# A change to a kernel

A Trainium2 kernel in Tile. Each change is traced through the code before it is run; then its result is given, and at the end why.

## The inputs

From the reference program:

~~~python
D_MODEL = 2048
BATCH = 1
SEQ = 512
DEPTH = 1
DEC_BATCH = 8
DEC_SEQ = 16
PAST_LEN = 512
CHUNK = 64
QBLOCK = 128
HEAD_DIM = 128
SB_HEADS = 6
BAND_HEADS = 6
MEM_HEADS = 4
SB_WIDTH = SB_HEADS * HEAD_DIM
BAND_WIDTH = BAND_HEADS * HEAD_DIM
MEM_WIDTH = MEM_HEADS * HEAD_DIM
N_MEM = 256
BAND_LEFT_CHUNKS = 8
BAND_ROWS = BAND_LEFT_CHUNKS * CHUNK
MAX_REL = 256
IN_WIDTH = 4 * SB_WIDTH + 4 * BAND_WIDTH + 2 * MEM_WIDTH + 3 * D_MODEL
RMS_EPS = 1e-6
NEG_INF = -1e30
kernel_name = "sandwich_gated_stickbreak_chunkband_stream_step"
_drawn_inputs = setup_inputs
def setup_inputs(seed: int = 0) -> dict:
    key = jax.random.key(seed)
    ks = jax.random.split(key, 24)
    nrm = lambda k, shape, scale: jax.random.normal(k, shape, jnp.float32) * scale
    band_rows = min(BAND_ROWS, PAST_LEN)
    return {
        'x_prompt': nrm(ks[0], (BATCH, SEQ, D_MODEL), 1.0),
        'x_sample': nrm(ks[1], (DEC_BATCH, DEC_SEQ, D_MODEL), 1.0),
        'cache_sb_k': nrm(ks[2], (DEPTH, DEC_BATCH, PAST_LEN, SB_HEADS, HEAD_DIM), 1.0),
        'cache_sb_v': nrm(ks[3], (DEPTH, DEC_BATCH, PAST_LEN, SB_HEADS, HEAD_DIM), 1.0),
        'cache_band_k': nrm(ks[4], (DEPTH, DEC_BATCH, band_rows, BAND_HEADS, HEAD_DIM), 1.0),
        'cache_band_v': nrm(ks[5], (DEPTH, DEC_BATCH, band_rows, BAND_HEADS, HEAD_DIM), 1.0),
        'cache_mem_k': nrm(ks[6], (DEPTH, DEC_BATCH, N_MEM, MEM_HEADS, HEAD_DIM), 1.0),
        'cache_mem_v': nrm(ks[7], (DEPTH, DEC_BATCH, N_MEM, MEM_HEADS, HEAD_DIM), 1.0),
        'mem_prompt': nrm(ks[8], (BATCH, N_MEM, D_MODEL), 1.0),
        'g_pre': 1.0 + nrm(ks[9], (DEPTH, D_MODEL), 0.02),
        'w_in': nrm(ks[10], (DEPTH, D_MODEL, IN_WIDTH), D_MODEL ** -0.5),
        'rel_bias': nrm(ks[11], (DEPTH, BAND_HEADS, 2 * MAX_REL + 1), 0.1),
        'g_mem': 1.0 + nrm(ks[12], (DEPTH, D_MODEL), 0.02),
        'w_mem_kv': nrm(ks[13], (DEPTH, D_MODEL, 2 * MEM_WIDTH), D_MODEL ** -0.5),
        'w_up_sb': nrm(ks[14], (DEPTH, SB_WIDTH, D_MODEL), SB_WIDTH ** -0.5),
        'w_up_band': nrm(ks[15], (DEPTH, BAND_WIDTH, D_MODEL), BAND_WIDTH ** -0.5),
        'w_up_mem': nrm(ks[16], (DEPTH, MEM_WIDTH, D_MODEL), MEM_WIDTH ** -0.5),
        'w_out': nrm(ks[17], (DEPTH, D_MODEL, D_MODEL), D_MODEL ** -0.5),
        'g_post': 1.0 + nrm(ks[18], (DEPTH, D_MODEL), 0.02),
    }
def setup_inputs(seed=0):
    import zlib
    import numpy as np
    out = dict(_drawn_inputs(seed))
    spreads = {}
    factors = {'rel_bias': 4.855, 'g_mem': 2.902, 'g_post': 4.021}
    for name, (base, spread) in spreads.items():
        noise = np.random.default_rng([zlib.crc32(name.encode()), seed]).standard_normal(out[name].shape)
        drawn = base * np.exp(spread * noise) if base else spread * noise
        out[name] = __import__('jax').numpy.asarray(drawn.astype(out[name].dtype))
    for name, factor in factors.items():
        out[name] = (out[name] * factor).astype(out[name].dtype)
    return out
~~~

## The kernel

This version passes the check below. Parts that the changes do not touch are left out, as marked.

~~~python
from contextlib import ExitStack
import concourse.bass as bass
import concourse.tile as tile
from concourse import mybir
from concourse.masks import make_identity
from concourse._compat import with_exitstack
F32 = mybir.dt.float32
F32R = mybir.dt.float32r
AF = mybir.ActivationFunctionType
ALU = mybir.AluOpType
AX = mybir.AxisListType
PSUM = bass.MemoryType.PSUM
DRAM = bass.MemoryType.DRAM
P = 128
D = 2048
KB = D // P
KH = KB // 2
TP = 512
NB = 8
TS = 16
NT = TP + NB * TS
HF = NT // 2
PAST = 512
NMEM = 256
REL = 256
EXT = 656
EPS = 1e-6
NEG = -1e30
SCALE = 128.0 ** -0.5
B = dict(wr=3, wh=4, wl=4, kc=2, kt=4, vc=8, b=2, e=2, raw=1, q=1, k=1, v=1, wt=1)
LATE = 4
FIRST = 4
C_SB, C_BD, C_MM, C_GATE = 0, 3072, 6144, 7168
# ... lines 34 to 41 left out
):
    nc = tc.nc
    PE, ACT, DVE, POOL, SP = nc.tensor, nc.scalar, nc.vector, nc.gpsimd, nc.sync
    KQ = SP
# ... lines 46 to 48 left out
    pw = ctx.enter_context(tc.tile_pool(name="pw", bufs=2))
    const = ctx.enter_context(tc.tile_pool(name="const", bufs=1))
    xs = ExitStack()
    xpool = xs.enter_context(tc.tile_pool(name="xpool", bufs=1, side="right"))
    dpool = ctx.enter_context(tc.tile_pool(name="dpool", bufs=1, space=DRAM))
    ident = const.tile([P, P], F32, name="ident")
    make_identity(nc, ident)
    msb = const.tile([P, P], F32, name="msb")
    nsb = const.tile([P, P], F32, name="nsb")
    xq = [[None, None], [None, None]]
    for i, j in ((0, 0), (1, 0), (0, 1), (1, 1)):
        xq[i][j] = tuple(xpool.tile([P, KH, HF], F32R, name=f"x{n}{i}{j}") for n in "hl")
    rext_d = dpool.tile([6, EXT], F32, name="rext_d")
    kv_d = dpool.tile([NMEM, 1024], F32, name="kv_d")
    osg_d = [dpool.tile([P, NT], F32, name=f"osg_d{i}") for i in range(16)]
    b12_d = dpool.tile([P, KH, HF], F32, name="b12_d")
    raw_d = [[dpool.tile([P, NT], F32, name=f"raw_d{n}_{h}") for h in range(6)] for n in range(4)]
    sig_d = [dpool.tile([P, NT], F32, name=f"sig_d{i}") for i in range(3 * KB)]
    def rows_of(prompt, sample, t):
        return prompt[t * P:(t + 1) * P] if t < 4 else sample
    def by_stream(ap):
        return ap.rearrange("p (a j i) -> p j a i", a=2, i=TS)
    def by_group(ap):
        return ap.rearrange("p (j a i) -> p j a i", a=2, i=TS)
    def split(hi, lo, src):
        ACT.copy(hi, src)
        DVE.tensor_tensor(lo, src, hi.bitcast(F32), op=ALU.subtract)
    class Slab:
        def __init__(self, tiles, step):
            self.tiles, self.step = tiles, step
        def __getitem__(self, at):
            return self.tiles[at[1] // self.step][:, at[1] % self.step]
    def parts_of(srcs, pool=None, bufs=None):
        hs, ls = [], []
        for src in srcs:
            shape = list(src.shape)
            wh = (pool or pw).tile(shape, F32R, tag="wh", name="wh", bufs=bufs or B["wh"])
            wl = (pool or pw).tile(shape, F32R, tag="wl", name="wl", bufs=bufs or B["wl"])
            split(wh, wl, src)
            hs.append(wh)
            ls.append(wl)
        step = srcs[0].shape[1]
        return Slab(hs, step), Slab(ls, step)
    def load_w(src, shape, pool=None, bufs=None):
        raw = pw.tile(shape, F32, tag="wr", name="wr", bufs=B["wr"])
        SP.dma_start(raw, src)
        step = 512 // shape[2]
        return parts_of([raw[:, k:min(k + step, shape[1])] for k in range(0, shape[1], step)], pool, bufs)
    def rms_scale(ss, pool, tag):
        t = pool.tile([P, 4], F32, tag=tag, name=tag)
        v, s, r, q = (t[:, i:i + 1] for i in range(4))
        DVE.tensor_scalar(v, ss, 1.0 / D, EPS, op0=ALU.mult, op1=ALU.add)
        ACT.activation(s, v, AF.Sqrt)
        DVE.reciprocal(r, s)
        DVE.tensor_tensor(q, r, r, op=ALU.mult)
        DVE.tensor_tensor(q, q, v, op=ALU.mult)
        DVE.tensor_scalar(q, q, -0.5, 1.5, op0=ALU.mult, op1=ALU.add)
        DVE.tensor_tensor(r, r, q, op=ALU.mult)
        return r
    def last_on(engine):
        return next(i for i in reversed(nc.cur_bb.bb.instructions) if i.engine == engine.engine)
    last_mm, back = None, False
    psx = ExitStack()
    ps_acc = psx.enter_context(tc.tile_pool(name="ps_acc", bufs=2, space=PSUM))
    ps_a = psx.enter_context(tc.tile_pool(name="ps_a", bufs=4, space=PSUM))
    def bank(name, own=False):
        return ps_a.tile([P, 512], F32, tag="ps" if own else "pa", name=name, bufs=1 if own else 3)
    def mm3(out, ah, al, bh, bl, start, stop):
        PE.matmul(out, ah, bh, start=start, stop=False)
        PE.matmul(out, ah, bl, start=False, stop=False)
        PE.matmul(out, al, bh, start=False, stop=stop)
    def proj(w, col, kn, src, acc, half=8, back=False):
        starts = range(0, kn, half)
        for i0, k0 in enumerate(reversed(starts) if back else starts):
            n = min(half, kn - k0)
            wh, wl = load_w(w[k0 * P:(k0 + n) * P, col:col + P].rearrange("(k p) c -> p k c", p=P), [P, n, P])
            for k in range(n):
                bh, bl = src(k0 + k)
                first, last = i0 == 0 and k == 0, i0 == len(starts) - 1 and k == n - 1
                for a, b, f, l in ((wh, bh, True, False), (wh, bl, False, False), (wl, bh, False, True)):
                    for s in range(2):
                        PE.matmul(acc[:, s, :HF], a[:, k], b[s],
                                  start=first and f, stop=last and l)
    def x_proj(col, acc):
        nonlocal last_mm, back
        with tc.issue_after(last_mm or last_on(PE)):
            proj(w_in, col, KB, x_src, acc, back=back)
        last_mm, back = last_on(PE), False
    def x_src(k):
        h, l = ([xq[k // KH][j][n][:, k % KH] for j in range(2)] for n in range(2))
        return h, l
    def new_acc():
        return ps_acc.tile([P, 2, 512], F32, tag="acc", name="acc")
    def halves(t):
        return t.rearrange("p (s n) -> p s n", s=2)
    with ExitStack() as m0:
        pm = m0.enter_context(tc.tile_pool(name="pm", bufs=1))
        rb = pm.tile([6, 2 * REL + 1], F32, name="rb")
        rext = pm.tile([6, EXT], F32, name="rext")
        def sumsq(xr):
            junk = pm.tile([P, D], F32, tag="junk", name="junk")
            ss = pm.tile([P, 1], F32, tag="ss", name="ss", bufs=2)
            ACT.activation(junk, xr, AF.Square, accum_out=ss)
            return ss
        def raw_rows():
            return pm.tile([P, D], F32, tag="xr", name="xr", bufs=4)
        gm = pm.tile([KB, P], F32, name="gm")
        SP.dma_start(gm, g_mem.rearrange("l (k p) -> (l k) p", p=P))
        grow = pm.tile([1, D], F32, name="grow")
        SP.dma_start(grow, g_pre[0:1, :])
        ones = pm.tile([1, P], F32, name="ones")
        POOL.memset(ones, 1.0)
        mem = [raw_rows() for _ in range(2)]
        def load_mem(q):
            for t in range(2):
                SP.dma_start(mem[t][:, q * 512:(q + 1) * 512], mem_prompt[0, t * P:(t + 1) * P, q * 512:(q + 1) * 512])
# ... lines 165 to 167 left out
        gT = pm.tile([P, KB], F32, name="gT")
        DVE.tensor_copy(gT, tp[:, :KB])
        mh = pm.tile([P, KB, NMEM], F32R, name="mh")
        ml = pm.tile([P, KB, NMEM], F32R, name="ml")
        def mem_blocks(k0):
            tp = bank("tp", k0 % 8 == 6).rearrange("p (k n) -> p k n", k=2)
            for kk in range(2):
                k = k0 + kk
                for t in range(2):
                    PE.transpose(tp[:, kk, t * P:(t + 1) * P], mem[t][:, k * P:(k + 1) * P], ident)
                g = gT[:, k:k + 1]
                ACT.activation(mh[:, k], tp[:, kk], AF.Copy, scale=g)
                DVE.scalar_tensor_tensor(ml[:, k], tp[:, kk], g, mh[:, k].bitcast(F32),
                                         op0=ALU.mult, op1=ALU.subtract)
        mtmp = pm.tile([P, P], F32, name="mtmp")
        POOL.memset(mtmp, 1.0)
        POOL.affine_select(mtmp, mtmp, pattern=[[-TS, NB], [-1, TS]], compare_op=ALU.is_gt,
                           fill=0.0, base=0, channel_multiplier=1)
        POOL.affine_select(mtmp, mtmp, pattern=[[TS, NB], [0, TS]], compare_op=ALU.is_ge,
                           fill=0.0, base=TS - 1, channel_multiplier=-1)
# ... lines 188 to 190 left out
        gbx = pm.tile([P, D], F32, name="gbx")
        mr = []
        def mem_rms():
            for t in range(2):
                mr.append(rms_scale(sumsq(mem[t]), pm, f"rsm{t}"))
        xrs = []
        def load_x(t):
            xrs.append(raw_rows())
            SP.dma_start(xrs[t], rows_of(x_p, x_s, t))
# ... lines 200 to 214 left out
        def load_bias():
            SP.dma_start(rb, rel_bias[0])
            DVE.tensor_copy(rext[:, 0:384], rb[:, 129:513])
            DVE.tensor_copy(rext[:, 384:EXT], rb[:, 512:513].to_broadcast([6, EXT - 384]))
            POOL.dma_start(rext_d, rext)
        extra = {}
        def spread_g():
            for n in range(4):
                t = bank("gb", n == 3)
                PE.matmul(t, ones, grow[:, n * 512:(n + 1) * 512], start=True, stop=True)
                ACT.copy(gbx[:, n * 512:(n + 1) * 512], t)
        for at, f in (*((0, lambda q=q: load_mem(q)) for q in range(1, 4)), (2, spread_g),
                      *((at, lambda t=t: load_x(t)) for t, at in enumerate((4, 5, 7, 8, 9))), (6, mem_rms),
                      *((at, lambda t=t: norm_x(t)) for t, at in enumerate((5, 6, 8, 9, 10))), (15, load_bias)):
            extra.setdefault(at, []).append(f)
        for cb in range(2):
            acc = new_acc()
# ... lines 232 to 243 left out
            kv = pm.tile([P, 2, 512], F32, tag="kv", name="kv")
# ... lines 245 to 248 left out
    stg = ctx.enter_context(tc.tile_pool(name="stg", bufs=3))
    def zero_padded(nkb):
        qm = pa.tile([P, 4, 64], F32, name=f"qm{nkb}")
        wTm = pa.tile([P, nkb, 4, 64], F32, name="wTm")
        for t in (qm, wTm):
            POOL.memset(t, 0.0)
        return qm, wTm
    def masked(t, lead):
        ap = t[:, 0, 0, 0:TS] if lead else t[:, 0, 0:TS]
        part = list(ap.ap[0])
        n = (lead or 1) * 4
        return bass.AP(tensor=ap.tensor, offset=ap.offset, ap=[part, [64, n], [48, 2], [1, TS]])
    def ext_ap(h, off, dims):
        t = rext_d[h:h + 1, off:off + 1]
        return bass.AP(tensor=t.tensor, offset=t.offset, ap=dims)
    def ins_of(x):
        return x.ins if hasattr(x, "ins") else x
    def interleave(*gens):
        gens = list(gens)
        while gens:
            for g in list(gens):
                try:
                    next(g)
                except StopIteration:
                    gens.remove(g)
    def loaded(n, h):
        t = pa.tile([P, NT], F32, tag=f"l{n}", name=f"l{n}")
        SP.dma_start(t, raw_d[n][h])
        return t
    def transposed(col, n, raw):
        if raw is not None:
            return loaded(n, raw)
        acc = new_acc()
        x_proj(col, acc)
        t = pa.tile([P, NT], F32, tag=f"l{n}", name=f"l{n}")
        ACT.copy(halves(t), acc[:, :, :HF])
        return t
    def head_q(col, need_new=True, raw=None):
        t = transposed(col, 0, raw)
        qs = t[:, TP:]
        qh = pa.tile([P, TP], F32R, tag="qh", name="qh", bufs=B["q"])
        ql = pa.tile([P, TP], F32R, tag="ql", name="ql", bufs=B["q"])
        split(qh, ql, t[:, :TP])
        qr = None
        if need_new:
            qr = pa.tile([P, P], F32, tag="qr", name="qr")
            ACT.copy(by_group(qr), by_stream(qs))
        DVE.tensor_copy(masked(qm, 0), by_stream(qs))
        return qh, ql, qr
    def natural_new(src, outs, name):
        new = pa.tile([P, P], F32, tag=name, name=name)
        t1 = bank("t1")
        PE.transpose(t1[:, :P], src[:, TP:], ident)
        ACT.copy(new, t1[:, :P])
        POOL.dma_start(outs, new)
        return new
    def head_k(col, outp, outs, raw):
        kr = transposed(col, 1, raw)
        kh = pa.tile([P, TP], F32R, tag="kh", name="kh", bufs=B["k"])
        kl = pa.tile([P, TP], F32R, tag="kl", name="kl", bufs=B["k"])
        split(kh, kl, kr[:, :TP])
        nat = pa.tile([P, TP], F32, tag="nat", name="natk")
        DVE.transpose(nat, kr[:, :TP])
        for a in range(4):
            KQ.dma_start(outp[:, 32 * a:32 * a + 32].rearrange("(c i) j -> i c j", i=32),
                         nat[32 * a:32 * a + 32].rearrange("p (c j) -> p c j", j=32))
        natural_new(kr, outs, "kn")
        kn = pa.tile([P, P], F32, tag="knT", name="knT")
        ACT.copy(kn, kr[:, TP:])
        return kn, kh, kl
    def head_v(col, outp, outs, raw):
        vt = transposed(col, 2, raw)
        nat = pa.tile([P, 4, P], F32, tag="nat", name="nat")
        t0 = bank("t0")
        for t in range(4):
            PE.transpose(t0[:, t * P:(t + 1) * P], vt[:, t * P:(t + 1) * P], ident)
        DVE.tensor_copy(nat, t0.rearrange("p (t n) -> p t n", t=4))
        POOL.dma_start(outp.rearrange("(t p) e -> p t e", p=P), nat)
        vn = natural_new(vt, outs, "vn")
        vh = pa.tile([P, 4, P], F32R, tag="vh", name="vh", bufs=B["v"])
        vl = pa.tile([P, 4, P], F32R, tag="vl", name="vl", bufs=B["v"])
        split(vh, vl, nat)
        return vn, vh, vl
    def head_g(col, raw=None):
        sg = stg.tile([P, NT], F32, tag="sig", name="sg")
        if raw is not None:
            SP.dma_start(sg, raw_d[3][raw])
            return sg
        acc = new_acc()
        x_proj(col, acc)
        ACT.activation(halves(sg), acc[:, :, :HF], AF.Sigmoid)
        DVE.tensor_tensor(halves(sg), acc[:, :, :HF], halves(sg), op=ALU.mult)
        return sg
    def w_tiles():
        return (pa.tile([P, 1024], F32R, tag="wth", name="wth", bufs=B["wt"]), pa.tile([P, 1024], F32R, tag="wtl", name="wtl", bufs=B["wt"]))
    def causal_prompt(q, k, v, sg, kind, strip):
        qh, ql, kh, kl, vh, vl = *q, *k, *v
        for pair in (1, 0):
            nkb = 2 * pair + 2
            wth, wtl = (t.rearrange("p (k n) -> p k n", n=256) for t in w_tiles())
            POOL.memset(wth[:, nkb - 1, 0:P].bitcast(F32), 0.0)
            POOL.memset(wtl[:, nkb - 1, 0:P].bitcast(F32), 0.0)
            for ql_ in (1, 0):
                qb = 2 * pair + ql_
                nk = (qb + 1) * P
                n = max(256, nk)
                c = slice(qb * P, (qb + 1) * P)
                s = bank("s")
                mm3(s[:, :n], qh[:, c], ql[:, c], kh[:, :n], kl[:, :n], True, True)
                b = pa.tile([P, NT], F32, tag="b", name="b", bufs=B["b"])
                if kind == "sb":
                    e = pa.tile([P, NT], F32, tag="e", name="e", bufs=B["e"])
                    ACT.activation(b[:, :nk], s[:, :nk], AF.Sigmoid, scale=SCALE)
                    ACT.activation(e[:, :nk], s[:, :nk], AF.Sigmoid, scale=-SCALE)
                    for t, f in ((b, 0.0), (e, 1.0)):
                        POOL.affine_select(t[:, nk - P:nk], t[:, nk - P:nk], pattern=[[-1, P]],
                                           compare_op=ALU.is_gt, fill=f, base=0, channel_multiplier=1)
                    stick(b, e, nk)
                else:
                    DVE.scalar_tensor_tensor(b[:, :nk], s[:, :nk], SCALE, strip[:, 0:nk][:, ::-1],
                                             op0=ALU.mult, op1=ALU.add)
                    softmax(b[:, :nk], b[:, :nk])
                yield
                tp = bank("tp")
                for kb in range(qb + 1):
                    PE.transpose(tp[:, kb * P:(kb + 1) * P], b[:, kb * P:(kb + 1) * P], ident)
                cc = slice(ql_ * P, (ql_ + 1) * P)
                split(wth[:, :qb + 1, cc], wtl[:, :qb + 1, cc], tp[:, :nk].rearrange("p (k n) -> p k n", n=P))
                yield
            o = bank("o")
            for kb in range(nkb):
                mm3(o[:, :256], vh[:, kb], vl[:, kb], wth[:, kb], wtl[:, kb], kb == 0, kb == nkb - 1)
            c = slice(pair * 256, pair * 256 + 256)
            DVE.tensor_tensor(sg[:, c], o[:, :256], sg[:, c], op=ALU.mult)
            yield
    def stick(b, e, n):
        DVE.tensor_tensor_scan(e[:, 0:n][:, ::-1], e[:, 0:n][:, ::-1], e[:, 0:n][:, ::-1], 1.0,
                               op0=ALU.mult, op1=ALU.bypass)
        DVE.tensor_tensor(b[:, 0:n - 1], b[:, 0:n - 1], e[:, 1:n], op=ALU.mult)
    def softmax(p, s, scale=1.0):
        t = pa.tile([P, 3], F32, tag="sm", name="sm", bufs=4)
        DVE.tensor_reduce(t[:, 0:1], s, op=ALU.max, axis=AX.X, negate=True)
        if scale != 1.0:
            DVE.tensor_scalar(t[:, 0:1], t[:, 0:1], scale, None, op0=ALU.mult)
        ACT.activation(p, s, AF.Exp, bias=t[:, 0:1], scale=scale, accum_out=t[:, 1:2])
        DVE.reciprocal(t[:, 2:3], t[:, 1:2])
        DVE.tensor_scalar(p, p, t[:, 2:3], None, op0=ALU.mult)
    def mem_prompt_att(q, k, v, sg):
        qh, ql, kh, kl, vh, vl = *q, *k, *v
        wth, wtl = (t.rearrange("p (k n) -> p k n", n=512) for t in w_tiles())
        for qb in range(4):
            c = slice(qb * P, (qb + 1) * P)
            s = bank("s")
            mm3(s[:, :NMEM], qh[:, c], ql[:, c], kh, kl, True, True)
            b = pa.tile([P, NT], F32, tag="b", name="b", bufs=B["b"])[:, :NMEM]
            softmax(b, s[:, :NMEM], SCALE)
            yield
            tp = bank("tp")
            for kb in range(2):
                PE.transpose(tp[:, kb * P:(kb + 1) * P], b[:, kb * P:(kb + 1) * P], ident)
            split(wth[:, :, c], wtl[:, :, c], tp[:, :NMEM].rearrange("p (k n) -> p k n", n=P))
            yield
        o = bank("o")
        for kb in range(2):
            mm3(o, vh[:, kb], vl[:, kb], wth[:, kb], wtl[:, kb], kb == 0, kb == 1)
        DVE.tensor_tensor(sg[:, :TP], o, sg[:, :TP], op=ALU.mult)
    def sample_att(ck, cv, qr, kr, vn, sg, kind, strips):
        nkb = ck.shape[1] // P
        nc_ = nkb * P
        new = kind != "mm"
        vcs = {}
        def load_v(b):
            t = pa.tile([P, 4, P], F32, tag="vc", name="vc", bufs=B["vc"])[:, :nkb]
            SP.dma_start(t, cv[b].rearrange("(k p) e -> p k e", p=P))
            return t
        def load_k(b):
            t = pa.tile([P, 32, 32], F32, tag="kc", name="kc", bufs=B["kc"])[:, :2 * nc_ // 32]
            for a in range(4):
                SP.dma_start(t[32 * a:32 * a + 32],
                             ck[b:b + 2, :, 32 * a:32 * a + 32].rearrange("b (c j) i -> j (b c) i", j=32))
            return t.rearrange("p c i -> p (c i)")
        s = bank("s", True)
        for par in range(2):
            kts = []
            for j in range(0, 4, 2):
                kc = load_k(4 * par + j)
                for h in range(2):
                    kt = pa.tile([P, TP], F32, tag="kt", name="kt", bufs=B["kt"])[:, :nc_]
                    DVE.transpose(kt, kc[:, h * nc_:(h + 1) * nc_])
                    kts.append(kt)
                    yield
            def score(j):
                return PE.matmul(s[32 * j:32 * j + 32, :nc_], qm[:, j, par * 32:par * 32 + 32], kts[j],
                                 start=par == 0, stop=par == 1, tile_position=(0, 32 * j))
            with tc.issue_after(ins_of(score(3))):
                for j in range(3):
                    score(j)
            yield
        at = "b" if kind == "sb" else "e"
        b = pa.tile([P, NT], F32, tag=at, name=at, bufs=B[at])[:, :NT if new else nc_]
        if new:
            s2 = bank("s2")
            PE.matmul(s2[:, :P], qr, kr, start=True, stop=True)
        if kind == "sb":
            e = pa.tile([P, NT], F32, tag="e", name="e", bufs=B["e"])
            for src, c in ((s, slice(0, TP)), (s2[:, :P], slice(TP, NT))):
                ACT.activation(b[:, c], src, AF.Sigmoid, scale=SCALE)
                ACT.activation(e[:, c], src, AF.Sigmoid, scale=-SCALE)
            POOL.tensor_tensor(b[:, TP:], b[:, TP:], msb, op=ALU.mult)
            DVE.tensor_tensor(e[:, TP:], e[:, TP:], nsb, op=ALU.max)
            stick(b, e, NT)
        elif kind == "bd":
            for src, c, st in ((s, slice(0, TP), strips[0]), (s2[:, :P], slice(TP, NT), strips[1])):
                DVE.scalar_tensor_tensor(b[:, c], src, SCALE, st[:, ::-1], op0=ALU.mult, op1=ALU.add)
            softmax(b, b)
        else:
            softmax(b[:, :nc_], s[:, :nc_], SCALE)
        yield
        for b_ in range(NB):
            vcs[b_] = load_v(b_)
        tp = bank("tp")
        for kb in range(nkb):
            PE.transpose(tp[:, kb * P:(kb + 1) * P], b[:, kb * P:(kb + 1) * P], ident)
        ACT.copy(masked(wTm, nkb), tp[:, :nc_].rearrange("p (j a i) -> p j a i", a=2, i=TS))
        o = bank("o")
        if new:
            t2 = bank("t2")
            PE.transpose(t2[:, :P], b[:, TP:], ident)
            wn = pa.tile([P, P], F32, tag="wn", name="wn")
            DVE.tensor_copy(wn, t2[:, :P])
        yield
        steps = [(par, kb) for par in range(2) for kb in range(nkb)]
        if new:
            steps = ["new"] + steps
        for i, st in enumerate(steps):
            for j in range(4):
                if st == "new":
                    l, r = wn[:, 32 * j:32 * j + 32], vn
                else:
                    par, kb = st
                    l, r = wTm[:, kb, j, par * 32:par * 32 + 32], vcs[4 * par + j][:, kb]
                PE.matmul(o[32 * j:32 * j + 32, :P], l, r, start=i == 0, stop=i == len(steps) - 1,
                          tile_position=(0, 32 * j))
        on = pa.tile([P, P], F32, tag="on", name="on")
        ACT.copy(on, o[:, :P])
        yield
        t3 = bank("t3")
        PE.transpose(t3[:, :P], on, ident)
        sv = by_stream(sg[:, TP:])
        DVE.tensor_tensor(sv, by_group(t3[:, :P]), sv, op=ALU.mult)
    def spill(osg, i):
        POOL.dma_start(osg_d[i], osg)
    def tokens(t):
        return t.rearrange("l b t h e -> (l b t) h e")
    def causal_head(i):
        kind, h, c0 = ("sb", i, C_SB) if i < 6 else ("bd", i - 6, C_BD)
        ck, cv = ((cache_sb_k, cache_sb_v), (cache_band_k, cache_band_v))[i // 6]
        kp, vp, ks, vs = ((sbk_p, sbv_p, sbk_s, sbv_s), (bdk_p, bdv_p, bdk_s, bdv_s))[i // 6]
        strip, strips = None, None
        if kind == "bd":
            strip = pa.tile([P, 512], F32, tag="strip", name="strip")
            SP.dma_start(strip, ext_ap(h, 0, [[1, P], [1, 512]]))
            st1 = pa.tile([P, 512], F32, tag="st1", name="st1")
            for bb in range(NB):
                SP.dma_start(st1[bb * TS:(bb + 1) * TS], ext_ap(h, 128, [[1, TS], [1, 512]]))
            st2 = pa.tile([P, P], F32, tag="st2", name="st2")
            st3 = pa.tile([P, P], F32, tag="st3", name="st3")
            for bb in range(NB):
                SP.dma_start(st3[bb * TS:(bb + 1) * TS], ext_ap(h, 112, [[1, TS], [0, NB], [1, TS]]))
            with tc.issue_after(last_on(POOL)):
                POOL.memset(strip[0:64, 0:64], NEG)
                for base, cm, step in ((TS - P, 1, TS), (P - 1, -1, -TS)):
                    POOL.affine_select(st3, st3, pattern=[[step, NB], [0, TS]], compare_op=ALU.is_ge,
                                       fill=NEG, base=base, channel_multiplier=cm)
                POOL.tensor_copy(st2.rearrange("p (a j i) -> p a j i", a=2, i=TS),
                                 st3.rearrange("p (j a i) -> p a j i", a=2, i=TS))
            strips = (st1, st2)
        raw = h if kind == "bd" else None
        sg = head_g(c0 + 2304 + h * P, raw)
        vn, vh, vl = head_v(c0 + 1536 + h * P, tokens(vp)[:, h], tokens(vs)[:, h], raw)
        qh, ql, qr = head_q(c0 + h * P, True, raw)
        kr, kh, kl = head_k(c0 + 768 + h * P, tokens(kp)[:, h], tokens(ks)[:, h], raw)
        interleave(
            causal_prompt((qh, ql), (kh, kl), (vh, vl), sg, kind, strip),
            sample_att(ck[0, :, :, h], cv[0, :, :, h], qr, kr, vn, sg, kind, strips))
        spill(sg, i)
    def mem_head(h):
        vn = pa.tile([P, 4, P], F32, tag="nat", name="vnm")[:, :2]
        kn = pa.tile([P, NT], F32, tag="l1", name="knm")[:, :NMEM].rearrange("p (t e) -> p t e", t=2)
        for t, o in ((kn, 0), (vn, 512)):
            SP.dma_start(t, kv_d[:, o + h * P:o + (h + 1) * P].rearrange("(t p) e -> p t e", p=P))
        vh = pa.tile([P, 4, P], F32R, tag="vh", name="vh", bufs=B["v"])[:, :2]
        vl = pa.tile([P, 4, P], F32R, tag="vl", name="vl", bufs=B["v"])[:, :2]
        split(vh, vl, vn)
        qh, ql, _ = head_q(C_MM + h * P, need_new=False)
        sg = head_g(C_MM + 512 + h * P)
        tp = bank("tp")
        for t in range(2):
            PE.transpose(tp[:, t * P:(t + 1) * P], kn[:, t], ident)
        kh = pa.tile([P, TP], F32R, tag="kh", name="kh", bufs=B["k"])[:, :NMEM]
        kl = pa.tile([P, TP], F32R, tag="kl", name="kl", bufs=B["k"])[:, :NMEM]
        split(kh, kl, tp[:, :NMEM])
        interleave(
            mem_prompt_att((qh, ql), (kh, kl), (vh, vl), sg),
            sample_att(cache_mem_k[0, :, :, h], cache_mem_v[0, :, :, h], None, None, None, sg, "mm", None))
        spill(sg, 12 + h)
    b11, b12, b21, b22 = xq[0][0], xq[0][1], xq[1][0], xq[1][1]
    gs = ExitStack()
    tpool = gs.enter_context(tc.tile_pool(name="tpool", bufs=1, reuse_waits="tile"))
    def operand(n, pool):
        return tuple(pool.tile([P, KH, HF], F32R, name=f"t{c}{n}") for c in "hl")
    def put_sig(i, sig):
        ACT.dma_start(sig_d[i], sig)
    def gate(i):
        acc = new_acc()
        x_proj(C_GATE + i * P, acc)
        sig = stg.tile([P, NT], F32, tag="sig", name="sig")
        ACT.activation(halves(sig), acc[:, :, :HF], AF.Sigmoid)
        put_sig(i, sig)
    t2, t1 = operand(2, tpool), operand(1, tpool)
    tpool2 = gs.enter_context(tc.tile_pool(name="tpool2", bufs=1, reuse_waits="tile"))
    t3, t4 = b12, operand(4, tpool2)
    sw = gs.enter_context(tc.tile_pool(name="sw", bufs=1, reuse_waits="tile"))
    def staged(slab):
        if slab:
            return sw.tile([P, 2, HF], F32, tag="wr2", name="r3", bufs=B["wr"])
        return sw.tile([P, 2, HF], F32, tag="rx", name="rx")
    def sums(k):
        r2, r1, r4 = (sw.tile([P, 2, HF], F32, tag="ws", name="rs", bufs=3) for _ in range(3))
        r3 = staged(k < 6)
        ks = slice(k, k + 2)
        for eng, t, q in ((DVE, r1, b11), (POOL, r2, b22), (DVE, r3, b12), (POOL, r4, b21)):
            eng.tensor_tensor(t, q[0][:, ks].bitcast(F32), q[1][:, ks].bitcast(F32), op=ALU.add)
        POOL.dma_start(b12_d[:, ks], r3)
        for eng, t, x, y in ((POOL, r1, r3, r1), (POOL, r3, r2, r3), (POOL, r2, r2, r1), (DVE, r4, r4, r2)):
            eng.tensor_tensor(t, x, y, op=ALU.subtract)
        for t, r in ((t1, r1), (t2, r2), (t4, r4)):
            split(t[0][:, ks], t[1][:, ks], r)
        return lambda: split(t3[0][:, ks], t3[1][:, ks], r3)
    third = []
    for i in range(FIRST):
        gate(i)
        third.append(sums(2 * i))
    def load_quads(col, places=(0, 1, 0, 1)):
        raws = []
        for h in range(2):
            for c in range(2):
                pool, n = ((pw, "wr"), (sw, "wr2"))[places[2 * h + c]]
                t = pool.tile([P, 4, 2 * P], F32, tag=n, name=n, bufs=B["wr"])
                r = (h * KH + c * 4) * P
                SP.dma_start(t, w_in[r:r + 4 * P, col:col + 2 * P].rearrange("(k p) c -> p k c", p=P))
                raws.append(t)
        return [[[raws[2 * h + c][:, :, b * P:(b + 1) * P] for c in range(2)] for h in range(2)] for b in range(2)]
    def pieces(t):
        return [t[:, 4 * c:4 * c + 4] for c in range(2)]
    def block_pair(col, put, first=False, last=False):
        (a11, a12), (a21, a22) = load_quads(col, (0, 0, 0, 1) if first else (0, 1, 0, 1))
        def comb(eng, a, b, op):
            t = sw.tile([P, KH, P], F32, tag="ws", name="ws", bufs=3)
            for c, o in enumerate(pieces(t)):
                eng.tensor_tensor(o, a[c], b[c], op=op)
            return pieces(t)
        def product(bank_, w, x, first):
            wh, wl = parts_of(w)
            for k in range(KH):
                for n, (a, b) in enumerate(((wh, x[0]), (wh, x[1]), (wl, x[0]))):
                    PE.matmul(bank_, a[:, k], b[:, k], start=first and k == 0 and n == 0, stop=k == KH - 1 and n == 2,
                              skip_group_check=not first)
        def half(own=False):
            return bank("q", own)[:, :HF]
        o0, o1 = (stg.tile([P, NT], F32, tag="sig", name="sig") for _ in range(2))
        lo, hi = slice(0, HF), slice(HF, NT)
        def add(t, q):
            DVE.tensor_tensor(t, t, q, op=ALU.add)
# ... lines 623 to 627 left out
        ACT.copy(o0[:, lo], qa)
        product(qb, a12, b21, True)
        add(o0[:, lo], qb)
        if first:
            for f in third:
                f()
        product(qa, s2, t2, False)
        ACT.copy(o0[:, hi], qa)
        if last:
            product(qa, s3, t3, False)
            ACT.copy(o1[:, hi], qa)
            for k in range(0, KH, 2):
                r = staged(k % 4 == 0)
                SP.dma_start(r, b12_d[:, k:k + 2])
                split(b12[0][:, k:k + 2], b12[1][:, k:k + 2], r)
        qc = half()
        product(qc, s1, t1, True)
        if last:
            add(o1[:, hi], qc)
        else:
            ACT.copy(o1[:, hi], qc)
        s4 = s2
        for a, b in zip(a12, s2):
            POOL.tensor_tensor(b, a, b, op=ALU.subtract)
        if not last:
            product(qa, s3, t3, False)
            add(o1[:, hi], qa)
        product(qc, s4, b22, False)
        add(o0[:, hi], qc)
        put(0, o0, None)
        product(qa, a22, t4, False)
        put(1, o1, qa)
    def put_gate(i):
        def put(n, t, q):
            if q is None:
                ACT.activation(t, t, AF.Sigmoid)
            else:
                ACT.activation(t[:, HF:], t[:, HF:], AF.Sigmoid)
                ACT.activation(t[:, :HF], q, AF.Sigmoid)
            put_sig(i + n, t)
        return put
    def put_raw(n, h):
        def put(b, t, q):
            if q is not None:
                ACT.copy(t[:, :HF], q)
            if n == 3:
                u = sw.tile([P, NT], F32, tag="sl", name="sl")
                ACT.activation(u, t, AF.Sigmoid)
                POOL.tensor_tensor(u, u, t, op=ALU.mult)
                t = u
            POOL.dma_start(raw_d[n][h + b], t)
        return put
    pairs = [(C_BD + 768 * n + h * P, put_raw(n, h)) for n in range(4) for h in range(0, 6, 2)]
    pairs += [(C_GATE + i * P, put_gate(i)) for i in range(FIRST, 3 * KB, 2)]
    for n, (col, put) in enumerate(pairs):
        block_pair(col, put, n == 0, n == len(pairs) - 1)
    gs.close()
    back = True
    with tc.tile_pool(name="att", bufs=1, reuse_waits="tile") as pa:
        qm, wTm = zero_padded(4)
        for h in (0, 6, 1, 12, 7, 2, 8, 3, 13, 9, 4, 5, 14, 10, 15, 11):
            if h < 12:
                causal_head(h)
            else:
                mem_head(h - 12)
    xs.close()
    br = ExitStack()
    po = br.enter_context(tc.tile_pool(name="osgp", bufs=6, side="right", reuse_waits="tile"))
    pm = br.enter_context(tc.tile_pool(name="mraw", bufs=1, side="right", reuse_waits="tile"))
    merged = pm.tile([P, KB, NT], F32, name="merged")
    branches = ((w_up_sb, 6, 0, 0), (w_up_mem, 4, 12, 2 * KB), (w_up_band, 6, 6, KB))
    parts, mark = {}, None
    def load_o(i):
        r = po.tile([P, NT], F32, tag="or", name="or", bufs=2)
        SP.dma_start(r, osg_d[i])
        hh = po.tile([P, NT], F32R, tag="oh", name="oh")
        ll = po.tile([P, NT], F32R, tag="ol", name="ol")
        split(hh, ll, r)
        return hh, ll
    def o_src(k):
        return [[t[:, j * HF:(j + 1) * HF] for j in range(2)] for t in parts[k]]
    def up(i):
# ... lines 710 to 712 left out
        if j == 0:
            for h in range(nh):
                parts[h] = load_o(i0 + h)
                if i == 0:
                    mark = last_on(SP)
        acc = new_acc()
        with tc.issue_after(mark if i > 1 else last_mm):
            proj(w_up[0], j * P, nh, o_src, acc)
        sig = po.tile([P, NT], F32, tag="sig", name="sig", bufs=3)
        with tc.issue_after(mark):
            SP.dma_start(sig, sig_d[g0 + j])
        if i < KB:
            DVE.tensor_tensor(halves(merged[:, j]), acc[:, :, :HF], halves(sig), op=ALU.mult)
        else:
            DVE.tensor_tensor(halves(sig), acc[:, :, :HF], halves(sig), op=ALU.mult)
            POOL.tensor_tensor(merged[:, j], merged[:, j], sig, op=ALU.add)
    for i in range(3 * KB):
        up(i)
    gparts = [None] * KB
    early = ExitStack()
    for at, ks in ((ctx, range(KH, KB, 2)), (early, range(0, KH, 2))):
        pool = at.enter_context(tc.tile_pool(name=f"gpool{ks[0]}", bufs=1, reuse_waits="tile"))
        for k in ks:
            t = [pool.tile([P, 2, NT], F32R, name=f"g{c}{k}") for c in "hl"]
            gparts[k:k + 2] = [[u[:, n] for u in t] for n in range(2)]
    for j in range(KB):
        split(*gparts[j], merged[:, j])
    br.close()
    psx.close()
    py = ctx.enter_context(tc.tile_pool(name="py", bufs=1, side="right", reuse_waits="tile"))
    ps_y = ctx.enter_context(tc.tile_pool(name="ps_y", bufs=8, space=PSUM, reuse_waits="tile"))
    gpb = py.tile([P, D], F32, name="gpb")
    SP.dma_start(gpb, g_post[0:1, :].to_broadcast([P, D]))
    POOL.tensor_scalar(gpb, gpb, -0.5, None, op0=ALU.mult)
    yt = [py.tile([P, D], F32, name=f"yt{t}") for t in range(5)]
    ssq = py.tile([P, 5, 4], F32, name="ssq")
    part = py.tile([P, 5], F32, name="part")
    for cb in range(4):
        cs = slice(cb * 512, (cb + 1) * 512)
        accs = [ps_y.tile([P, 512], F32, tag="ya", name="ya") for _ in range(5)]
        def w_slab(k0, *where):
            return load_w(w_o[k0 * P:(k0 + 2) * P, cs].rearrange("(k p) c -> p k c", p=P), [P, 2, 512], *where)
        def mm(t, k0, wh, wl):
            c = slice(t * P, (t + 1) * P)
            for kk in range(2):
                k = k0 + kk
                gh, gl = (g[:, c] for g in gparts[k])
                mm3(accs[t], gh, gl, wh[:, kk], wl[:, kk], k == 0, k == KB - 1)
        def square(t):
            sq = py.tile([P, 512], F32, tag="sq2", name="sq2", bufs=1)
            ACT.activation(sq, accs[t], AF.Square, scale=D ** -0.5, accum_out=ssq[:, t, cb:cb + 1])
        def scale(t):
            DVE.tensor_tensor(yt[t][:, cs], accs[t], gpb[:, cs], op=ALU.mult)
# ... lines 766 to 776 left out
        px = ctx.enter_context(tc.tile_pool(name="px", bufs=1, reuse_waits="tile"))
        slabs = [(k0, *w_slab(k0, py, 2 * LATE)) for k0 in range(KB - 2 * late, KB, 2)]
        xres = []
        for t in (4, 0, 1, 2, 3):
            x = px.tile([P, D], F32, name=f"xres{t}")
# ... lines 782 to 785 left out
        for t, x in zip((4, 0, 1, 2, 3), xres):
# ... lines 787 to 790 left out
            n = py.tile([P, 4], F32, tag="n", name="n", bufs=2)
# ... lines 792 to 803 left out
_INS = ['x_prompt', 'x_sample', 'cache_sb_k', 'cache_sb_v', 'cache_band_k', 'cache_band_v',
        'cache_mem_k', 'cache_mem_v', 'mem_prompt', 'g_pre', 'w_in', 'rel_bias', 'g_mem',
        'w_mem_kv', 'w_up_sb', 'w_up_band', 'w_up_mem', 'w_out', 'g_post']
_OUTS = [(1, 512, 2048), (8, 16, 2048)] + [(1, 1, 512, 6, 128)] * 4 + [(1, 1, 256, 4, 128)] * 2 \
    + [(1, 8, 16, 6, 128)] * 4
def kernel(**inputs):
# ... lines 810 to 814 left out
    for name in _INS:
        a = np.ascontiguousarray(inputs[name])
        arrays[f"in_{name}_dram"] = a
        args.append(nc.dram_tensor(f"in_{name}_dram", a.shape, mybir.dt.from_np(a.dtype), kind="ExternalInput").ap())
    for i, shape in enumerate(_OUTS):
        args.append(nc.dram_tensor(f"out_{i}_dram", shape, F32, kind="ExternalOutput").ap())
# ... lines 821 to 825 left out
~~~

## The check

Each version is built for the chip and then run in the instruction-level simulator with its race detector on. The run must end, and the outputs must be finite and agree with the reference within bounds. A version can fail by a data race, a semaphore race, a deadlock, NaN or inf, wrong values, a read of memory that it has not written, or a refusal by the build. The simulator fills memory that was never written with NaN and refuses most reads of bytes that still belong to an earlier tile. Tile gives a tile its slot at its first write; tiles of one tag take their slots in the order in which the code first writes them, while other ready work may be reordered; a deadlock over slots is found when the kernel is built. The race detector takes semaphore waits and drains, with what follows from them, as order. Queue order serves between TensorE's matmuls and transposes, except in the row-tile case below; on another engine it does not order a compute instruction's write after an earlier compute instruction's read, whatever the distance. It also counts as data races, when nothing orders them, two engines on one PSUM bank and 32-partition quadrant, reads included; two matmuls from different row tiles of one tiling mode into one bank and quadrant; and two Pool instructions in which different Q7 cores both read or both write the same 16 partitions, the cores being counted from each operand's start partition. A wait on an engine's compute instruction covers its earlier compute instructions. Most reads of SBUF or PSUM bytes last written under another tensor's name are refused, padding included.

## Change 1, to the kernel above

~~~diff
--- before.py
+++ after.py
@@ -283,52 +283,6 @@
         t = pa.tile([P, NT], F32, tag=f"l{n}", name=f"l{n}")
         ACT.copy(halves(t), acc[:, :, :HF])
         return t
-    def head_q(col, need_new=True, raw=None):
-        t = transposed(col, 0, raw)
-        qs = t[:, TP:]
-        qh = pa.tile([P, TP], F32R, tag="qh", name="qh", bufs=B["q"])
-        ql = pa.tile([P, TP], F32R, tag="ql", name="ql", bufs=B["q"])
-        split(qh, ql, t[:, :TP])
-        qr = None
-        if need_new:
-            qr = pa.tile([P, P], F32, tag="qr", name="qr")
-            ACT.copy(by_group(qr), by_stream(qs))
-        DVE.tensor_copy(masked(qm, 0), by_stream(qs))
-        return qh, ql, qr
-    def natural_new(src, outs, name):
-        new = pa.tile([P, P], F32, tag=name, name=name)
-        t1 = bank("t1")
-        PE.transpose(t1[:, :P], src[:, TP:], ident)
-        ACT.copy(new, t1[:, :P])
-        POOL.dma_start(outs, new)
-        return new
-    def head_k(col, outp, outs, raw):
-        kr = transposed(col, 1, raw)
-        kh = pa.tile([P, TP], F32R, tag="kh", name="kh", bufs=B["k"])
-        kl = pa.tile([P, TP], F32R, tag="kl", name="kl", bufs=B["k"])
-        split(kh, kl, kr[:, :TP])
-        nat = pa.tile([P, TP], F32, tag="nat", name="natk")
-        DVE.transpose(nat, kr[:, :TP])
-        for a in range(4):
-            KQ.dma_start(outp[:, 32 * a:32 * a + 32].rearrange("(c i) j -> i c j", i=32),
-                         nat[32 * a:32 * a + 32].rearrange("p (c j) -> p c j", j=32))
-        natural_new(kr, outs, "kn")
-        kn = pa.tile([P, P], F32, tag="knT", name="knT")
-        ACT.copy(kn, kr[:, TP:])
-        return kn, kh, kl
-    def head_v(col, outp, outs, raw):
-        vt = transposed(col, 2, raw)
-        nat = pa.tile([P, 4, P], F32, tag="nat", name="nat")
-        t0 = bank("t0")
-        for t in range(4):
-            PE.transpose(t0[:, t * P:(t + 1) * P], vt[:, t * P:(t + 1) * P], ident)
-        DVE.tensor_copy(nat, t0.rearrange("p (t n) -> p t n", t=4))
-        POOL.dma_start(outp.rearrange("(t p) e -> p t e", p=P), nat)
-        vn = natural_new(vt, outs, "vn")
-        vh = pa.tile([P, 4, P], F32R, tag="vh", name="vh", bufs=B["v"])
-        vl = pa.tile([P, 4, P], F32R, tag="vl", name="vl", bufs=B["v"])
-        split(vh, vl, nat)
-        return vn, vh, vl
     def head_g(col, raw=None):
         sg = stg.tile([P, NT], F32, tag="sig", name="sg")
         if raw is not None:
@@ -339,6 +293,29 @@
         ACT.activation(halves(sg), acc[:, :, :HF], AF.Sigmoid)
         DVE.tensor_tensor(halves(sg), acc[:, :, :HF], halves(sg), op=ALU.mult)
         return sg
+    def split_q(t, need_new=True):
+        qh = pa.tile([P, TP], F32R, tag="qh", name="qh")
+        ql = pa.tile([P, TP], F32R, tag="ql", name="ql")
+        split(qh, ql, t[:, :TP])
+        qr = None
+        if need_new:
+            qr = pa.tile([P, P], F32, tag="qr", name="qr")
+            ACT.copy(by_group(qr), by_stream(t[:, TP:]))
+        DVE.tensor_copy(masked(qm, 0), by_stream(t[:, TP:]))
+        return qh, ql, qr
+    def natural_new(src, outs, name):
+        new = pa.tile([P, P], F32, tag=name, name=name, bufs=2)
+        t1 = bank("t1")
+        PE.transpose(t1[:, :P], src[:, TP:], ident)
+        ACT.copy(new, t1[:, :P])
+        POOL.dma_start(outs, new)
+        return new
+    def split_v(nat):
+        vh = pa.tile([P, 4, P], F32R, tag="vh", name="vh")
+        vl = pa.tile([P, 4, P], F32R, tag="vl", name="vl")
+        n = nat.shape[1]
+        split(vh[:, :n], vl[:, :n], nat)
+        return vh, vl
     def w_tiles():
         return (pa.tile([P, 1024], F32R, tag="wth", name="wth", bufs=B["wt"]), pa.tile([P, 1024], F32R, tag="wtl", name="wtl", bufs=B["wt"]))
     def causal_prompt(q, k, v, sg, kind, strip):
@@ -412,15 +389,10 @@
         for kb in range(2):
             mm3(o, vh[:, kb], vl[:, kb], wth[:, kb], wtl[:, kb], kb == 0, kb == 1)
         DVE.tensor_tensor(sg[:, :TP], o, sg[:, :TP], op=ALU.mult)
-    def sample_att(ck, cv, qr, kr, vn, sg, kind, strips):
+    def sample_score(ck, qr, kr, kind, strips, left):
         nkb = ck.shape[1] // P
         nc_ = nkb * P
         new = kind != "mm"
-        vcs = {}
-        def load_v(b):
-            t = pa.tile([P, 4, P], F32, tag="vc", name="vc", bufs=B["vc"])[:, :nkb]
-            SP.dma_start(t, cv[b].rearrange("(k p) e -> p k e", p=P))
-            return t
         def load_k(b):
             t = pa.tile([P, 32, 32], F32, tag="kc", name="kc", bufs=B["kc"])[:, :2 * nc_ // 32]
             for a in range(4):
@@ -463,9 +435,16 @@
             softmax(b, b)
         else:
             softmax(b[:, :nc_], s[:, :nc_], SCALE)
-        yield
+        left.append(b)
+    def sample_out(cv, vn, sg, left, head):
+        nkb = cv.shape[1] // P
+        nc_ = nkb * P
+        new = vn is not None
+        b, vcs = left[0], []
         for b_ in range(NB):
-            vcs[b_] = load_v(b_)
+            t = pa.tile([P, 4, P], F32, tag="vc", name="vc", bufs=B["vc"])[:, :nkb]
+            SP.dma_start(t, cv[b_].rearrange("(k p) e -> p k e", p=P))
+            vcs.append(t)
         tp = bank("tp")
         for kb in range(nkb):
             PE.transpose(tp[:, kb * P:(kb + 1) * P], b[:, kb * P:(kb + 1) * P], ident)
@@ -496,14 +475,13 @@
         PE.transpose(t3[:, :P], on, ident)
         sv = by_stream(sg[:, TP:])
         DVE.tensor_tensor(sv, by_group(t3[:, :P]), sv, op=ALU.mult)
-    def spill(osg, i):
-        POOL.dma_start(osg_d[i], osg)
+        POOL.dma_start(osg_d[head], sg)
     def tokens(t):
         return t.rearrange("l b t h e -> (l b t) h e")
     def causal_head(i):
         kind, h, c0 = ("sb", i, C_SB) if i < 6 else ("bd", i - 6, C_BD)
         ck, cv = ((cache_sb_k, cache_sb_v), (cache_band_k, cache_band_v))[i // 6]
-        kp, vp, ks, vs = ((sbk_p, sbv_p, sbk_s, sbv_s), (bdk_p, bdv_p, bdk_s, bdv_s))[i // 6]
+        kp, vp, ks, vs = (tokens(t)[:, h] for t in ((sbk_p, sbv_p, sbk_s, sbv_s), (bdk_p, bdv_p, bdk_s, bdv_s))[i // 6])
         strip, strips = None, None
         if kind == "bd":
             strip = pa.tile([P, 512], F32, tag="strip", name="strip")
@@ -525,33 +503,52 @@
             strips = (st1, st2)
         raw = h if kind == "bd" else None
         sg = head_g(c0 + 2304 + h * P, raw)
-        vn, vh, vl = head_v(c0 + 1536 + h * P, tokens(vp)[:, h], tokens(vs)[:, h], raw)
-        qh, ql, qr = head_q(c0 + h * P, True, raw)
-        kr, kh, kl = head_k(c0 + 768 + h * P, tokens(kp)[:, h], tokens(ks)[:, h], raw)
-        interleave(
-            causal_prompt((qh, ql), (kh, kl), (vh, vl), sg, kind, strip),
-            sample_att(ck[0, :, :, h], cv[0, :, :, h], qr, kr, vn, sg, kind, strips))
-        spill(sg, i)
+        vt = transposed(c0 + 1536 + h * P, 2, raw)
+        nat = pa.tile([P, 4, P], F32, tag="nat", name="nat")
+        t0 = bank("t0")
+        for t in range(4):
+            PE.transpose(t0[:, t * P:(t + 1) * P], vt[:, t * P:(t + 1) * P], ident)
+        DVE.tensor_copy(nat, t0.rearrange("p (t n) -> p t n", t=4))
+        POOL.dma_start(vp.rearrange("(t p) e -> p t e", p=P), nat)
+        vn = natural_new(vt, vs, "vn")
+        qt = transposed(c0 + h * P, 0, raw)
+        kt = transposed(c0 + 768 + h * P, 1, raw)
+        v = split_v(nat)
+        qh, ql, qr = split_q(qt)
+        kh = pa.tile([P, TP], F32R, tag="kh", name="kh")
+        kl = pa.tile([P, TP], F32R, tag="kl", name="kl")
+        split(kh, kl, kt[:, :TP])
+        nat = pa.tile([P, TP], F32, tag="nat", name="natk")
+        DVE.transpose(nat, kt[:, :TP])
+        for a in range(4):
+            SP.dma_start(kp[:, 32 * a:32 * a + 32].rearrange("(c i) j -> i c j", i=32),
+                         nat[32 * a:32 * a + 32].rearrange("p (c j) -> p c j", j=32))
+        natural_new(kt, ks, "kn")
+        kn = pa.tile([P, P], F32, tag="knT", name="knT")
+        ACT.copy(kn, kt[:, TP:])
+        left = []
+        return (causal_prompt((qh, ql), (kh, kl), v, sg, kind, strip),
+                sample_score(ck[0, :, :, h], qr, kn, kind, strips, left),
+                sample_out(cv[0, :, :, h], vn, sg, left, i))
     def mem_head(h):
         vn = pa.tile([P, 4, P], F32, tag="nat", name="vnm")[:, :2]
         kn = pa.tile([P, NT], F32, tag="l1", name="knm")[:, :NMEM].rearrange("p (t e) -> p t e", t=2)
         for t, o in ((kn, 0), (vn, 512)):
             SP.dma_start(t, kv_d[:, o + h * P:o + (h + 1) * P].rearrange("(t p) e -> p t e", p=P))
-        vh = pa.tile([P, 4, P], F32R, tag="vh", name="vh", bufs=B["v"])[:, :2]
-        vl = pa.tile([P, 4, P], F32R, tag="vl", name="vl", bufs=B["v"])[:, :2]
-        split(vh, vl, vn)
-        qh, ql, _ = head_q(C_MM + h * P, need_new=False)
+        qt = transposed(C_MM + h * P, 0, None)
         sg = head_g(C_MM + 512 + h * P)
         tp = bank("tp")
         for t in range(2):
             PE.transpose(tp[:, t * P:(t + 1) * P], kn[:, t], ident)
-        kh = pa.tile([P, TP], F32R, tag="kh", name="kh", bufs=B["k"])[:, :NMEM]
-        kl = pa.tile([P, TP], F32R, tag="kl", name="kl", bufs=B["k"])[:, :NMEM]
+        vh, vl = split_v(vn)
+        qh, ql, _ = split_q(qt, False)
+        kh = pa.tile([P, TP], F32R, tag="kh", name="kh")[:, :NMEM]
+        kl = pa.tile([P, TP], F32R, tag="kl", name="kl")[:, :NMEM]
         split(kh, kl, tp[:, :NMEM])
-        interleave(
-            mem_prompt_att((qh, ql), (kh, kl), (vh, vl), sg),
-            sample_att(cache_mem_k[0, :, :, h], cache_mem_v[0, :, :, h], None, None, None, sg, "mm", None))
-        spill(sg, 12 + h)
+        left = []
+        return (mem_prompt_att((qh, ql), (kh, kl), (vh, vl), sg),
+                sample_score(cache_mem_k[0, :, :, h], None, None, "mm", None, left),
+                sample_out(cache_mem_v[0, :, :, h], None, sg, left, 12 + h))
     b11, b12, b21, b22 = xq[0][0], xq[0][1], xq[1][0], xq[1][1]
     gs = ExitStack()
     tpool = gs.enter_context(tc.tile_pool(name="tpool", bufs=1, reuse_waits="tile"))
@@ -685,11 +682,12 @@
     back = True
     with tc.tile_pool(name="att", bufs=1, reuse_waits="tile") as pa:
         qm, wTm = zero_padded(4)
+        rest = iter(())
         for h in (0, 6, 1, 12, 7, 2, 8, 3, 13, 9, 4, 5, 14, 10, 15, 11):
-            if h < 12:
-                causal_head(h)
-            else:
-                mem_head(h - 12)
+            prompt, score, out = causal_head(h) if h < 12 else mem_head(h - 12)
+            interleave(rest, prompt, score)
+            rest = out
+        interleave(rest)
     xs.close()
     br = ExitStack()
     po = br.enter_context(tc.tile_pool(name="osgp", bufs=6, side="right", reuse_waits="tile"))
~~~

### Trace

1. The hunks in order:
   - `head_q`, `natural_new`, `head_k` and `head_v` leave their first place.
   - `split_q` (tags `qh`, `ql`, `qr`; writes `qm`), `natural_new` (now `bufs=2`, tags `vn`, `kn`) and `split_v` (tags `vh`, `vl`) appear after `head_g`.
   - `sample_att` becomes `sample_score` (tags `kc`, `kt`, `b`, `e`, bank tag `ps`) and `sample_out` (tags `vc`, `wn`, `on`; `wTm`; banks `tp`, `t2`, `o`, `t3`). The list `left` joins them.
   - `spill` becomes the last line of `sample_out`.
   - `causal_head` and `mem_head` inline the setup, project or load V, Q and K before most splits, and return three generators.
   - The driver runs `interleave(rest, prompt, score)`, carries `out` into the next head, and drains it after the loop.

2. `split_q`, `split_v`. The `bufs=B["q"]`, `B["k"]` and `B["v"]` arguments were 1, and pool `att` has `bufs=1`, so slot counts stay. For a memory head `nat.shape[1]` is 2, so `split(vh[:, :n], vl[:, :n], nat)` writes blocks 0 and 1. `mem_prompt_att` reads `vh[:, kb]` for kb 0 and 1 only, so blocks 2 and 3 are never read. `qm` is rewritten by the next head's `split_q`, and its last reader is `score` of the preceding head, already exhausted by that head's `interleave`.

3. `natural_new`. Is `vn` of head n overwritten before the deferred output product? Setup n writes `vn`(n). Setup n+1 writes `vn`(n+1) into the second slot. Then `interleave` n+1 runs `l, r = wn[:, 32 * j:32 * j + 32], vn` for head n. Setup n+2 needs the first slot back, and by then `rest` for head n is exhausted. The two slots suffice, memory heads taking none.

4. Space. The growth is two [128,128] F32 slots, 1024 bytes per partition. The printed tiles alive in the attention phase are:
   - x quarters: 8 × 10240 = 81920.
   - `pw`: 3 × 4096 + 8 × 2048 = 28672, taking the printed shapes.
   - `stg`: 3 × 2560 = 7680. `const`: 1536. These come to 119808 with the two above.
   - `att`: l0–l2 7680, q and k halves 8192, `qr` and `knT` 1024, `vn` and `kn` 2048, `nat` 2048, v halves 4096, w halves 8192, `b` and `e` 10240, `sm` 128, `kc` 8192, `kt` 8192, `vc` 16384, `wn` and `on` 1024, strips 5120, `qm` and `wTm` 5120: 87680.

   The total is 207488, against about 208 KiB usable per partition by the Trainium skill's SBUF page. That leaves about 5,300 bytes on the printed tiles.

5. `left` and tag `b`. Can the held score tile starve the prompt's own `b` tiles, of which only two slots exist? A causal prompt yields twice per query block for four blocks and once per pair: 8 + 2 = 10. `sample_score` yields four times for `kt` plus once after the products, for two parities: 10. On trip 11 the prompt ends, and `score` then writes its `b` and appends it. So in an "sb" head every prompt `b` and `e` is first written before the held tile. A memory prompt has 8 yields and ends on trip 9, again earlier.
   The next writer of `b` or `e` is the next head's prompt, trip 1. Setup writes neither tag.

6. Release of the held tile. `interleave` steps `rest` first. Its first step has the `tp` transposes, `ACT.copy(masked(wTm, nkb), ...)`, `PE.transpose(t2[:, :P], b[:, TP:], ident)` and the copy into `wn`, all before its first yield. Thus every read of the held tile precedes the next prompt's first `b` in code. Whether slots rotate or come from a free pool, no first write waits for a code-later reader. A memory or band head holds an `e` slot instead, with the same last reader.

7. Is `left[0]` read while empty? A generator body starts at its first `next`, which comes one `interleave` after `score` finished. For head 0, `rest = iter(())` stops at once and is removed. For the last head (11), `interleave(rest)` after the loop runs while `att` is still open.

8. PSUM. ps_acc holds 2 tiles of 2 banks, and ps_a holds 3 `pa` and 1 `ps`: 8 banks, unchanged. With three generators interleaved, is any `pa` bank held over other steps?
   - Out step 1: `tp` is written and copied, then `t2` likewise. `o` is only named there.
   - Out step 2: all four column tiles of `o`, then `ACT.copy(on, o[:, :P])`, before the yield. Step 3: `t3`, written and read.
   - Prompt: `s` is consumed in its step, `tp` in the next, `o` in its own.
   - Score: only `s` with tag `ps` spans steps, and it has its own bank; `s2` is consumed in the last step.

   Since the slot is taken at first write, the early `bank("o")` blocks nothing. Each `pa` bank is written and consumed inside one step, so three cannot deadlock. Every accumulation group owns its bank, so no `first_mm` clears another group's bits, which the Trainium skill warns gives silent wrong sums.

9. `wTm` and `vc`. Out n first writes `wTm` and eight `vc` tiles in its step 1, after out n-1 has been exhausted one trip of the driver earlier. The reused slots belong to matmuls earlier in code. A memory head writes `masked(wTm, 2)` and reads kb 0 and 1; a later causal head rewrites all 4 blocks, and the zero gaps are untouched by either.

10. `sg` and the spill. `sg`(n) stays live through out n while `sg`(n+1) is written: two of the three `sig` slots. `sg`(n+2) comes after `POOL.dma_start(osg_d[head], sg)` for n. The prompt's multiplies into `sg`(n) were traced in the preceding `interleave`, and the sample multiply `sv` precedes the DMA in the same generator. The spill therefore depends on all writers, under the same tile. The indices `i` and `12 + h` match the old ones, and `load_o` reads `osg_d` after the final drain.

11. Inlined setup. V's `nat` is read by `POOL.dma_start(vp...)` and `split_v(nat)`; the name is rebound, and K's `nat` is first written by `DVE.transpose` after both. Memory's `knm` reuses tag `l1`, whose readers in the earlier head's setup all come earlier. `tokens(t)[:, h]` is applied once to each of four outputs, and `kp` and `ks` are used without a second application. `kn` takes the place of the old `kr`. The engines are those of the old lines (transposes on PE or DVE, PSUM reads on ACT or DVE), and no Pool operand lies in PSUM.

12. Manual edges. `tc.issue_after(last_on(POOL))` in a band head formerly pointed at or past the earlier spill. Now the deferred spill is traced later, so the edge points to an older Pool instruction. `strip`, `st2` and `st3` are ordered by their tile accesses, which include reads by head n's prompt and score, exhausted earlier. `x_proj` still points to the previous projection's last matmul. Every edge goes forward in code, so no cycle arises with the slot waits.

13. Left-out lines: the parts of `block_pair`, `norm_x` and `kernel` not printed have no changed text, and nothing above rests on them.

14. Weighing. No step ended in a fault. The riskiest new access is the read of the carried score tile and `vn` in the next head's interleave. `interleave(rest, prompt, score)`, with `rest` first, and `bufs=2` in `natural_new` close it. A modest risk stays with SBUF space, about 5 KiB free on the printed tiles. The forecast is that the version passes.

Verdict before the run: it passes the check (chance of passing: 90 in 100).

### Result

The version passed the check.

## Why change 1 passed

A near version produced NaN or inf:

~~~text
NonfiniteError: osg_d0_83 has 81920 nan elements, 100%
~~~

From that version to this one:

~~~diff
--- before.py
+++ after.py
@@ -437,5 +437,5 @@
             softmax(b[:, :nc_], s[:, :nc_], SCALE)
         left.append(b)
-    def sample_out(cv, vn, sg, left, i):
+    def sample_out(cv, vn, sg, left, head):
         nkb = cv.shape[1] // P
         nc_ = nkb * P
@@ -476,5 +476,5 @@
         sv = by_stream(sg[:, TP:])
         DVE.tensor_tensor(sv, by_group(t3[:, :P]), sv, op=ALU.mult)
-        POOL.dma_start(osg_d[i], sg)
+        POOL.dma_start(osg_d[head], sg)
     def tokens(t):
         return t.rearrange("l b t h e -> (l b t) h e")
~~~

Most easily broken is the spill that moved into `sample_out`. The body runs `for i, st in enumerate(steps)`, which rebinds any parameter called `i`. Here the parameter is `head`, so `POOL.dma_start(osg_d[head], sg)` still uses the number passed, `i` or `12 + h`, and all 16 buffers are written before `load_o` reads them.

In the near version the parameter was `i`. A causal head has 1 + 2 × 4 = 9 steps, so the loop leaves `i` at 8; a memory head has 2 × 2 = 4, leaving 3. Twelve heads would go to `osg_d[8]`, four to `osg_d[3]`, and the other fourteen buffers would never be written. The message agrees: `osg_d0_83` is NaN in 81920 elements, 100%, and 128 × 640 = 81920 is the whole tile. That unwritten memory holds NaN is a rule of the check; the rebinding is in the code. In the old kernel `spill(sg, i)` stood in `causal_head`, outside that loop's scope.

The deferred output itself holds: `rest` is stepped first, so the carried score is transposed before the next prompt's first `b`, and `bufs=2` keeps `vn` for one further head. A simulator pass settles nothing about a chip; a chip run is not run.

The trace in hindsight. The forecast was right. Steps 5, 6 and 3 decided it: 10 yields against 10, `rest` first, two `vn` slots.

Step 8 is false in "Every accumulation group owns its bank": the sample's `s` and `o` each hold four groups, one per 32-partition column tile, kept apart by quadrant. Step 6 is false for a memory head in "with the same last reader": there `new` is false, no `t2` transpose exists, and the `tp` transposes read the held tile last; the order it argues for still holds.

Step 10 says "The indices `i` and `12 + h` match the old ones". That is true, but only the arguments were compared; the loop variable in the body that receives them was not looked at, so the real risk of this spill went unnamed.

The pass settles the doubt about space, about 5,300 bytes free by the trace's sum, and shows no deadlock from the carried tile. No step rested on left-out lines.

To carry over. When a call moves into the end of another function body, check each name it uses against the loop variables already in that body: a parameter rebound by a loop sends the write to a wrong but legal index.
